# A change to a kernel

A Trainium2 kernel in Tile for eight cores. Each change is traced through the code before it is run; then its result is given, and at the end why.

## The inputs

From the reference program:

~~~python
D_MODEL = 2048
BATCH = 1
SEQ = 256
DEPTH = 2
N_MIXERS = 2
N_SSM_LAYERS = (DEPTH + 1) // 2
N_ATTN_LAYERS = DEPTH // 2
SSM_EXPAND = 2
D_INNER = SSM_EXPAND * D_MODEL
SSM_HEAD_DIM = 64
SSM_HEADS = D_INNER // SSM_HEAD_DIM
SSM_GROUPS = 8
SSM_STATE = 128
CONV_WIDTH = 4
CHUNK = 128
CONV_DIM = D_INNER + 2 * SSM_GROUPS * SSM_STATE
IN_PROJ_DIM = D_INNER + CONV_DIM + SSM_HEADS
ATTN_GROUPS = ((128, 1), (512, 4), (2048, 16))
N_ATTN_GROUPS = len(ATTN_GROUPS)
HEADS_PER_GROUP = 16
ATTN_HEAD_DIM = 64
ATTN_WIDTH = HEADS_PER_GROUP * ATTN_HEAD_DIM
QKV_DIM = 3 * N_ATTN_GROUPS * ATTN_WIDTH
D_FF = 4 * D_MODEL
EPS = 1e-5
kernel_name = "hybrid_ssd_dilated_alibi_trunk"
_drawn_inputs = setup_float32
def setup_float32(seed: int = 0) -> dict:
    key = jax.random.key(0)
    ks = jax.random.split(key, 20)
    f32 = jnp.float32
    nS, nA, L = N_SSM_LAYERS, N_ATTN_LAYERS, DEPTH
    def normal(k, shape, scale):
        return jax.random.normal(k, shape, f32) * scale
    x = jax.random.normal(ks[0], (BATCH, SEQ, D_MODEL), f32)
    norm_mix = 1.0 + normal(ks[1], (L, D_MODEL), 0.02)
    norm_mlp = 1.0 + normal(ks[2], (L, D_MODEL), 0.02)
    ssm_w_in = normal(ks[3], (nS, D_MODEL, IN_PROJ_DIM), D_MODEL ** -0.5)
    ssm_conv_w = normal(ks[4], (nS, CONV_WIDTH, CONV_DIM), CONV_WIDTH ** -0.5)
    ssm_conv_b = normal(ks[5], (nS, CONV_DIM), 0.02)
    dt0 = jnp.exp(jax.random.uniform(ks[6], (nS, SSM_HEADS), f32,
                                     math.log(1e-3), math.log(1e-1)))
    ssm_dt_bias = dt0 + jnp.log(-jnp.expm1(-dt0))
    ssm_a_log = jnp.log(jax.random.uniform(ks[7], (nS, SSM_HEADS), f32, 1.0, 16.0))
    ssm_d = 1.0 + normal(ks[8], (nS, SSM_HEADS), 0.02)
    ssm_norm_w = 1.0 + normal(ks[9], (nS, D_INNER), 0.02)
    ssm_w_out = normal(ks[10], (nS, D_INNER, D_MODEL), D_INNER ** -0.5)
    attn_w_qkv = normal(ks[11], (nA, D_MODEL, QKV_DIM), D_MODEL ** -0.5)
    attn_w_o = normal(ks[12], (nA, ATTN_WIDTH, D_MODEL), ATTN_WIDTH ** -0.5)
    mlp_w1 = normal(ks[13], (L, D_MODEL, D_FF), D_MODEL ** -0.5)
    mlp_w2 = normal(ks[14], (L, D_FF, D_MODEL), D_FF ** -0.5)
    final_norm = 1.0 + normal(ks[15], (D_MODEL,), 0.02)
    return {"x": x, "norm_mix": norm_mix, "norm_mlp": norm_mlp,
            "ssm_w_in": ssm_w_in, "ssm_conv_w": ssm_conv_w, "ssm_conv_b": ssm_conv_b,
            "ssm_dt_bias": ssm_dt_bias, "ssm_a_log": ssm_a_log, "ssm_d": ssm_d,
            "ssm_norm_w": ssm_norm_w, "ssm_w_out": ssm_w_out,
            "attn_w_qkv": attn_w_qkv, "attn_w_o": attn_w_o,
            "mlp_w1": mlp_w1, "mlp_w2": mlp_w2, "final_norm": final_norm}
def setup_float32(seed=0):
    import zlib
    import numpy as np
    out = dict(_drawn_inputs(seed))
    spreads = {}
    factors = {'norm_mlp': 2.763, 'ssm_d': 5.63, 'ssm_norm_w': 3.545, 'final_norm': 2.749}
    for name, (base, spread) in spreads.items():
        noise = np.random.default_rng([zlib.crc32(name.encode()), seed]).standard_normal(out[name].shape)
        drawn = base * np.exp(spread * noise) if base else spread * noise
        out[name] = __import__('jax').numpy.asarray(drawn.astype(out[name].dtype))
    for name, factor in factors.items():
        out[name] = (out[name] * factor).astype(out[name].dtype)
    return out
def setup_inputs():
    return {k: jnp.asarray(v).astype(jnp.bfloat16) for k, v in setup_float32(0).items()}
~~~

## The kernel

This version passes the check below. Parts that the changes do not touch are left out, as marked.

~~~python
import numpy as np
import ml_dtypes
from concourse import mybir, bass
BF = mybir.dt.bfloat16
F32 = mybir.dt.float32
I32 = mybir.dt.int32
ACT = mybir.ActivationFunctionType
ALU = mybir.AluOpType
AX = mybir.AxisListType
CORES = ("core_a", "core_b", "hbm")
EPS = 1e-5
NEG = -1e30
DEPTH = 3
def input_shard_spec():
    return {
        "ssm_w_out": (None, CORES, None),
        "attn_w_o": (None, CORES, None),
        "mlp_w1": (None, None, CORES),
        "mlp_w2": (None, CORES, None),
    }
def _consts():
    i = np.arange(128)
    ident = np.eye(128)
# ... lines 24 to 44 left out
def kernel(tc, ins, outs):
    nc = tc.nc
    PS = bass.MemoryType.PSUM
# ... lines 48 to 53 left out
    with ExitStack() as es:
        P = es.enter_context(tc.tile_pool(name="p", bufs=1))
        W = es.enter_context(tc.tile_pool(name="w", bufs=1))
        T = es.enter_context(tc.tile_pool(name="t", bufs=2))
        ACC = es.enter_context(tc.tile_pool(name="acc", bufs=6, space=PS))
        SM = es.enter_context(tc.tile_pool(name="sm", bufs=2, space=PS))
        es.enter_context(nc.allow_low_precision("bf16 kernel"))
        ET = mybir.EngineType
        es.enter_context(tc.manual_schedule(engines={ET.PE, ET.Activation, ET.DVE, ET.SP}))
        def acc(shape, dt=F32, nm="acc"):
            return ACC.tile(shape, dt, name=nm, tag="acc")
        def sm(shape, dt=F32, nm="sm"):
            return SM.tile(shape, dt, name=nm, tag="sm")
        xf = []
        for h in range(2):
            t = W.tile([128, 2048], BF, name=f"xf{h}", tag=f"w2_3_{h}")
# ... lines 70 to 72 left out
        vn = P.tile([128, 128], BF, name="vn")
        vec = P.tile([128, 128], BF, name="vec")
        nc.vector.memset(vn[:], 0.0)
        nc.vector.memset(vec[:], 0.0)
        epst = P.tile([128, 1], F32, name="epst")
# ... lines 78 to 82 left out
        cm = P.tile([128, 528], BF, name="cm")
        aq.dma_start(out=cm[:], in_=d_main[:, :])
        ident, uincl, lstrict, meanm, sel = (cm[:, 0:128], cm[:, 128:256], cm[:, 256:384], cm[:, 384:512], cm[:, 512:528])
        aq.dma_start(out=vn[0:32, :], in_=ins["norm_mix"].rearrange("l (m p) -> (l m) p", p=128))
        warm = P.tile([128, 1], F32, name="warm")
        nc.scalar.activation(warm[:], epst[:], ACT.Sqrt)
        expd = P.tile([8, 512], BF, name="expd")
        hv = P.tile([128, 16], BF, name="hv")
# ... lines 91 to 102 left out
        dsk = P.tile([8, 1], BF, name="dsk")
# ... lines 104 to 107 left out
        def wload(out, in_):
            d = nc.sync.dma_start(out=out, in_=in_)
            while gate:
                tc.add_manual_dep(d.ins, gate.pop().ins.name,
                                  mybir.DependencyInfo(mybir.DependencyClass.Sync, mybir.DependencyReason.DATA), reason="after exchange")
            if len(chain) >= DEPTH:
                tc.add_manual_dep(d.ins, chain[-DEPTH].ins.name,
                                  mybir.DependencyInfo(mybir.DependencyClass.Sync, mybir.DependencyReason.DATA), reason="queue depth")
            chain.append(d)
        def wtile(tag, shape):
            return W.tile(shape, BF, name=tag, tag=tag)
        def kview(ap):
            return ap.rearrange("(k p) c -> p k c", p=128)
        wx = []
        for q in range(4):
            t = wtile(f"s{q}", [128, 4, 512])
            wload(out=t[:], in_=kview(win[0, q * 512:(q + 1) * 512, bass.ds(pid * 512 + 4096, 512)]))
            wx.append(t)
            if q == 0:
                nc.sync.dma_start(out=xf[1][:], in_=ins["x"][0, 128:256, :])
        wdt = wtile("wdt", [128, 16, 8])
        wload(out=wdt[:], in_=kview(win[0, :, bass.ds(pid * 8 + 10240, 8)]))
        wbc = []
        for b in range(2):
            t = wtile(f"bc{b}", [128, 16, 128])
            wload(out=t[:], in_=kview(win[0, :, bass.ds(pid * 128 + 8192 + b * 1024, 128)]))
            wbc.append(t)
        xo = W.tile([32, 2048], BF, name="xo", tag="w2_2_1")
        nc.sync.dma_start(out=xo[:], in_=ins["x"][0].rearrange("(h t) f -> h t f", h=2)[:, bass.ds(pid * 16, 16), :])
        wz = []
        for q in range(4):
            t = wtile(f"s{4 + q}", [128, 4, 512])
            wload(out=t[:], in_=kview(win[0, q * 512:(q + 1) * 512, bass.ds(pid * 512, 512)]))
            wz.append(t)
        wout = []
        for n in range(4):
            t = wtile(f"wo{n}", [128, 4, 512])
            wload(out=t[:], in_=kview(ins["ssm_w_out"][0, :, n * 512:(n + 1) * 512]))
            wout.append(t)
        def load_mlp(l, w1, w2):
            for fh in range(2):
                for q in range(4):
                    t = wtile(f"w1_{fh}_{q}", [128, 4, 512])
                    w1[fh][q] = t
                    wload(out=t[:], in_=kview(ins["mlp_w1"][l, q * 512:(q + 1) * 512, fh * 512:(fh + 1) * 512]))
                    yield 1
            for n in range(4):
                for q in range(2):
                    t = wtile(f"w2_{n}_{q}", [128, 4, 512])
                    w2[n][q] = t
                    wload(out=t[:], in_=kview(ins["mlp_w2"][l, q * 512:(q + 1) * 512, n * 512:(n + 1) * 512]))
                    yield 1
        rsb = [P.tile([128, 2048], BF, name=f"rsb{h}") for h in range(2)]
        agb = [P.tile([128, 8, 256], BF, name=f"agb{h}") for h in range(2)]
        shared = [t[:] for t in rsb + agb]
        cc = es.enter_context(tc.collective(replica_groups=[list(range(8))], shared_outs=shared, sems=24))
        sems = list(cc.sems)
        def do_ag(h, src):
            s = sems.pop(0)
            inc = cc.remote_dma_broadcast_einops(agb[h][:], src[:], remote_sem=s, repeat="R p f -> S p R f")
            cc.wait_inc(s, inc, acquire=[agb[h][:]])
        def do_rs2(h, c, src, cut=1024):
            s = sems.pop(0)
            cs = slice(cut, 2048) if c else slice(0, cut)
            inc = cc.remote_dma_broadcast_einops(rsb[h][:, cs], src[:, cs], remote_sem=s, rearrange="R (S a) f -> S (R a) f")
            cc.wait_inc(s, inc, acquire=[rsb[h][:, cs]])
        def do_rs(h, src):
            s = sems.pop(0)
            inc = cc.remote_dma_broadcast_einops(rsb[h][:], src[:], remote_sem=s, rearrange="R (S a) f -> S (R a) f")
            cc.wait_inc(s, inc, acquire=[rsb[h][:]])
        def rsqrt(out, ms, scale, n, tg):
            v = T.tile([128, n], F32, name="rv", tag="rv" + tg)
            nc.scalar.activation(v[:], ms, ACT.Sqrt, scale=scale, bias=epst[:])
            nc.vector.reciprocal(out, v[:])
        def rsqrt_dve(out, ms, scale, n, tg, fill=None):
            v = T.tile([128, n], F32, name="rv", tag="rv" + tg)
            w = T.tile([128, n], F32, name="rw", tag="rw" + tg)
            nc.vector.tensor_scalar(v[:], ms, scale, EPS, op0=ALU.mult, op1=ALU.add)
            nc.vector.tensor_scalar(out.bitcast(I32), v[:].bitcast(I32), -0.5, 1597463007.0, op0=ALU.mult, op1=ALU.add)
            step = (lambda: next(fill, None)) if fill is not None else (lambda: None)
            step()
            for _ in range(2):
                nc.vector.scalar_tensor_tensor(w[:], out, -0.5, out, op0=ALU.mult, op1=ALU.mult)
                step()
                nc.vector.tensor_tensor(w[:], w[:], v[:], op=ALU.mult)
                step()
                nc.vector.scalar_tensor_tensor(out, w[:], 1.5, out, op0=ALU.add, op1=ALU.mult)
        dgx = []
        def xin(h):
            jk = T.tile([128, 2048], BF, name="jk", tag="y4", bufs=2)
            ss = T.tile([128, 4], F32, name="ss")
            for c in range(2):
                ca, cb = c * 1024, c * 1024 + 512
                nc.scalar.activation(jk[:, ca:ca + 512], xf[h][:, ca:ca + 512], ACT.Square, accum_out=ss[:, 2 * c:2 * c + 1])
                nc.vector.scalar_tensor_tensor(jk[:, cb:cb + 512], xf[h][:, cb:cb + 512], 1.0, xf[h][:, cb:cb + 512],
                                               op0=ALU.mult, op1=ALU.mult, accum_out=ss[:, 2 * c + 1:2 * c + 2])
            st = T.tile([128, 1], F32, name="st")
            nc.vector.tensor_reduce(st[:], ss[:], axis=AX.X, op=ALU.add)
            r0 = T.tile([128, 1], F32, name="r0")
            rsqrt(r0[:], st[:], 1.0 / 2048, 1, f"x{h}")
            d = T.tile([128, 128], BF, name="dgx")
            nc.vector.tensor_scalar(d[:], ident, r0[:], None, op0=ALU.mult)
            dgx.append(d)
        def preload(func):
            nc.scalar.activation(warm[:], epst[:], func)
        def xtrans(h):
            for i in range(8):
                pt = acc([128, 2, 128], nm="pt")
                for k in range(2):
                    c = i * 2 + k
                    nc.tensor.matmul(pt[:, k], lhsT=xf[h][:, c * 128:(c + 1) * 128], rhs=dgx[h][:], start=True, stop=True)
                dst = agb[h][:].rearrange("p a b -> p (a b)")[:, i * 256:(i + 1) * 256].rearrange("p (k t) -> p k t", k=2)
                if i % 2 == 0:
                    nc.vector.tensor_tensor(dst, pt[:], vt[:, i * 2:i * 2 + 2].unsqueeze(2).broadcast_to([128, 2, 128]), op=ALU.mult)
                else:
                    for k in range(2):
                        nc.scalar.activation(dst[:, k], pt[:, k], ACT.Copy, scale=vt[:, i * 2 + k:i * 2 + k + 1])
        def warmup(n):
            pw_ = sm([128, 128], F32, "pwarm")
            for _ in range(n):
                nc.tensor.matmul(pw_[:], lhsT=vec0[:], rhs=vec0[:], start=True, stop=True)
        vec0 = P.tile([128, 128], BF, name="vec0")
# ... lines 230 to 232 left out
        vt = P.tile([128, 128], F32, name="vt")
# ... lines 234 to 238 left out
        xT = P.tile([128, 2, 16, 16], F32, name="xT")
        def xown():
            px = acc([128, 16, 32], nm="px")
            for m in range(16):
                nc.tensor.matmul(px[:, m, :], lhsT=xo[:, m * 128:(m + 1) * 128], rhs=cm[0:32, 0:32], start=True, stop=True)
            for h in range(2):
                nc.vector.tensor_copy(xT[:, h], px[:, :, h * 16:(h + 1) * 16])
        NS = [None, None]
        LAST = [None, None]
        def norm1q(h):
            sq = T.tile([128, 16, 16], BF, name="sq", tag=f"sq{h}", bufs=1)
            nc.scalar.activation(sq[:], xT[:, h], ACT.Square)
            NS[h] = [sq, None]
        def norm1g(h, g0):
            gx = T.tile([128, 16, 16], F32, name="gx", tag=f"gx{h}", bufs=1)
            nc.vector.tensor_tensor(gx[:], xT[:, h], vt[:, g0:g0 + 16].unsqueeze(2).broadcast_to([128, 16, 16]), op=ALU.mult)
            NS[h][1] = gx
        def norm1s(h):
            sq, _ = NS[h]
            sqs = T.tile([128, 16], BF, name="sqs", tag=f"sqs{h}", bufs=1)
            nc.vector.tensor_reduce(sqs[:], sq[:].rearrange("p m t -> p t m"), axis=AX.X, op=ALU.add)
            NS[h][0] = sqs
        def norm2(h, f):
            sqs, gx = NS[h]
            pst = sm([128, 16], F32, "pst")
            nc.tensor.matmul(pst[:], lhsT=meanm, rhs=sqs[:], start=True, stop=True)
            r = T.tile([128, 16], F32, name="r", tag=f"r{h}")
            f(r[:], pst[:], 1.0, 16, f"n{h}")
            hm = T.tile([128, 256], BF, name="hm", tag=f"hm{h}", bufs=1)
            LAST[0] = nc.vector.tensor_tensor(hm[:].rearrange("p (m t) -> p m t", m=16), gx[:], r[:].unsqueeze(1).broadcast_to([128, 16, 16]), op=ALU.mult)
            return hm
        def hk0(h, k):
            return agb[h][:].rearrange("p a b -> p (a b)")[:, k * 128:(k + 1) * 128]
        def hk(h, k):
            return agb[h][:, :, k * 16:(k + 1) * 16]
        ngA = P.tile([128, 8], F32, name="ngA")
        dch = P.tile([128, 4], F32, name="dch")
        dgD = P.tile([128, 4, 128], BF, name="dgD")
        dgW = wtile("dgb", [128, 24, 128])
# ... lines 278 to 296 left out
        uT = P.tile([128, 6, 260], BF, name="uT")
        nc.vector.memset(uT[:, :, 0:4], 0.0)
        state = P.tile([128, 512], BF, name="state")
        def b3(ap, n, m):
            return ap.unsqueeze(2).broadcast_to([128, n, m])
        R = [{}, {}]
        def dt2(h):
# ... lines 304 to 307 left out
            d0 = T.tile([128, 8], F32, name="d0")
            nc.vector.tensor_tensor(d0[:], pdt[:], hv[:, 0:8], op=ALU.add)
            dt = r["dt"] = T.tile([128, 8], F32, name="dt")
            nc.scalar.activation(dt[:], d0[:], ACT.Softplus)
            a = T.tile([128, 8], F32, name="a")
            nc.vector.tensor_tensor(a[:], dt[:], ngA[:], op=ALU.mult)
            ah = r["ah"] = T.tile([128, 8], BF, name="ah")
            nc.vector.tensor_copy(ah[:], a[:])
            al = r["al"] = T.tile([128, 8], BF, name="al")
            nc.vector.tensor_tensor(al[:], a[:], ah[:], op=ALU.subtract)
        def dt3(h):
# ... lines 319 to 325 left out
            ec = r["ec"] = T.tile([128, 16], F32, name="ec")
            nc.scalar.activation(ec[:], pc[:], ACT.Exp)
            aU = r["aU"] = T.tile([128, 2, 8, 128], BF, name="aU", tag="y4", bufs=2)
# ... lines 329 to 331 left out
        def dt4(h):
            r = R[h]
            LT = r["LT"] = T.tile([128, 8, 128], BF, name="LT", tag="b2", bufs=5)
            for g in range(2):
                pl = acc([128, 4, 128], nm="pl")
                for v in range(2):
                    nc.tensor.matmul(pl[:], lhsT=lstrict, rhs=r["aU"][:, v, g * 4:(g + 1) * 4, :], start=v == 0, stop=v == 1)
                nc.scalar.activation(LT[:, g * 4:(g + 1) * 4], pl[:], ACT.Exp)
        def s1x(h):
            o = 4 + h * 128
            pxx = acc([128, 4, 128], nm="pxx")
            for k in range(16):
                for m in range(4):
                    nc.tensor.matmul(pxx[:, m], lhsT=wx[k // 4][:, k % 4, m * 128:(m + 1) * 128], rhs=hk0(h, k),
                                     start=(k == 0 and m == 0), stop=k == 15, skip_group_check=True)
                    yield 1
            nc.scalar.activation(uT[:, 0:4, o:o + 128], pxx[:], ACT.Copy)
        def s1bc(h):
            o = 4 + h * 128
            pbc = acc([128, 2, 128], nm="pbc")
            for b in range(2):
                for k in range(16):
                    nc.tensor.matmul(pbc[:, b], lhsT=wbc[b][:, k, :], rhs=hk0(h, k),
                                     start=(k == 0 and b == 0), stop=k == 15, skip_group_check=True)
                    yield 1
            nc.vector.tensor_copy(uT[:, 4:6, o:o + 128], pbc[:])
        def s1z(h):
            r = R[h]
            pz = acc([128, 4, 128], nm="pz")
            for k in range(16):
                for m in range(4):
                    nc.tensor.matmul(pz[:, m], lhsT=wz[k // 4][:, k % 4, m * 128:(m + 1) * 128], rhs=hk0(h, k),
                                     start=(k == 0 and m == 0), stop=k == 15, skip_group_check=True)
                    yield 1
            zs = r["zs"] = T.tile([128, 4, 128], BF, name="zs", tag="b1", bufs=6)
            nc.scalar.activation(zs[:], pz[:], ACT.Silu)
        def conv(h):
            o = 4 + h * 128
            xs = R[h]["xs"] = T.tile([128, 6, 128], BF, name="xs")
            for g, ms in enumerate(((4, 5), (0, 1, 2, 3))):
                pcv = acc([128, 4, 128], nm="pcv")
                for i, m in enumerate(ms):
                    for t in range(4):
                        nc.tensor.matmul(pcv[:, i], lhsT=dgW[:, t * 6 + m, :], rhs=uT[:, m, o - 3 + t:o + 125 + t],
                                         start=t == 0, stop=t == 3)
                for i, m in enumerate(ms):
                    nc.scalar.activation(xs[:, m], pcv[:, i], ACT.Silu, bias=vt[:, 104 + m:105 + m])
        def ssd1(h):
# ... lines 380 to 383 left out
            cbm = T.tile([128, 128], BF, name="cbm")
            nc.vector.tensor_tensor(cbm[:], pcb[:], uincl, op=ALU.mult)
            M = r["M"] = T.tile([128, 8, 128], BF, name="M", tag="b2", bufs=5)
# ... lines 387 to 390 left out
            if h == 0:
                nc.tensor.transpose(pxt[:, 4], xs[:, 4], ident)
                btk = r["btk"] = T.tile([128, 128], BF, name="btk", tag="b1", bufs=6)
                nc.scalar.copy(btk[:], pxt[:, 4])
            xdt = r["xdt"] = T.tile([128, 512], BF, name="xdt", tag="b1", bufs=6)
            nc.vector.tensor_tensor(xdt[:].rearrange("p (j d) -> p j d", j=8), pxt[:, 0:4].rearrange("p m (j d) -> p (m j) d", d=64),
                                    b3(dt[:], 8, 64), op=ALU.mult)
        def ssd2(h):
            r = R[h]
            xs, ec, M, xdt = r["xs"], r["ec"], r["M"], r["xdt"]
            py = acc([128, 512], nm="py")
            for m in range(4):
                nc.tensor.matmul(py[:, m * 128:(m + 1) * 128], lhsT=xs[:, m], rhs=dgD[:, m, :], start=m == 0, stop=False, skip_group_check=True)
            for j in range(8):
                nc.tensor.matmul(py[:, j * 64:(j + 1) * 64], lhsT=M[:, j, :], rhs=xdt[:, j * 64:(j + 1) * 64], start=False, stop=True, skip_group_check=True)
            ygb = r["ygb"] = T.tile([128, 512], BF, name="ygb", tag="b1", bufs=6)
            if h == 0:
                nc.vector.tensor_copy(ygb[:], py[:])
            else:
                po = acc([128, 512], nm="poff")
                nc.tensor.matmul(po[:], lhsT=xs[:, 5], rhs=state[:], start=True, stop=True)
                t1 = T.tile([128, 512], F32, name="t1", tag="f3", bufs=2)
                nc.vector.tensor_tensor(t1[:].rearrange("p (j d) -> p j d", j=8), po[:].rearrange("p (j d) -> p j d", j=8),
                                        b3(ec[:, 0:8], 8, 64), op=ALU.mult)
                nc.vector.tensor_tensor(ygb[:], t1[:], py[:], op=ALU.add)
        def ssd_state1(h):
            r = R[h]
            xdd = r["xdd"] = T.tile([128, 512], BF, name="xdd", tag="b1", bufs=6)
            nc.vector.tensor_tensor(xdd[:].rearrange("p (j d) -> p j d", j=8), r["xdt"][:].rearrange("p (j d) -> p j d", j=8),
                                    b3(r["ec"][:, 8:16], 8, 64), op=ALU.mult)
        def ssd_state2(h):
            r = R[h]
            pst = acc([128, 512], nm="pstt")
            nc.tensor.matmul(pst[:], lhsT=r["btk"][:], rhs=r["xdd"][:], start=True, stop=True)
            nc.scalar.copy(state[:], pst[:])
        def ssd3(h):
            for _ in ssd3_gen(h):
                pass
        def ssd3_gen(h):
            r = R[h]
            pyt = sm([128, 4, 128], BF, "pyt")
            for m in range(4):
                nc.tensor.transpose(pyt[:, m], r["ygb"][:, m * 128:(m + 1) * 128], ident)
            yT = r["yT"] = T.tile([128, 4, 128], BF, name="yT", tag="b1", bufs=6)
            for m in range(4):
                nc.vector.scalar_tensor_tensor(yT[:, m], pyt[:, m], vt[:, 110 + m:111 + m], r["zs"][:, m], op0=ALU.mult, op1=ALU.mult)
                if m % 2:
                    yield
            yg = T.tile([128, 4, 128], F32, name="yg", tag="f3", bufs=2)
            nc.vector.tensor_tensor(yg[:], pyt[:], r["zs"][:], op=ALU.mult)
            ysq = r["ysq"] = T.tile([128, 4, 128], BF, name="ysq", tag="b1", bufs=6)
            nc.scalar.activation(ysq[:], yg[:], ACT.Square)
        def ystat(h):
            r = R[h]
            pss = sm([128, 1], F32, "pss")
            for m in range(4):
                nc.tensor.matmul(pss[:], lhsT=r["ysq"][:, m], rhs=meanm[:, 0:1], start=m == 0, stop=m == 3)
            ry = r["ry"] = T.tile([128, 1], F32, name="ry")
            (rsqrt if h else rsqrt_dve)(ry[:], pss[:], 4.0, 1, f"y{h}")
        def lastblock(lhs, rhs, nk, dst, scale=None):
            for c in range(2):
                pw = acc([128, 256], nm="pw")
                for k in range(nk):
                    nc.tensor.matmul(pw[:], lhsT=lhs(k), rhs=rhs(k, slice(c * 256, (c + 1) * 256)), start=k == 0, stop=k == nk - 1)
                    yield 2
                evac(c, dst[:, c * 256:(c + 1) * 256], pw[:], scale() if scale else None)
        def evac(n, dst, src, scale=None):
            if n % 2:
                if scale is None:
                    i = nc.vector.tensor_copy(dst, src)
                else:
                    i = nc.vector.tensor_scalar(dst, src, scale, None, op0=ALU.mult)
            else:
                if scale is None:
                    i = nc.scalar.copy(dst, src)
                else:
                    i = nc.scalar.activation(dst, src, ACT.Copy, scale=scale)
            LAST[n % 2] = i
        def outp(h):
            r = R[h]
            ys = T.tile([128, 2048], BF, name="ys", tag="y4", bufs=2)
            pws = []
            for n in range(3):
                pw = acc([128, 512], nm="pw")
                for k in range(4):
                    nc.tensor.matmul(pw[:], lhsT=r["yT"][:, k], rhs=wout[n][:, k, :], start=k == 0, stop=k == 3)
                    yield 4
                pws.append(pw)
                if n == 2 * h:
                    ystat(h)
                if n == 1 + h:
                    for i in range(2):
                        evac(i, ys[:, i * 512:(i + 1) * 512], pws[i][:], r["ry"][:])
                    do_rs2(h, 0, ys)
                if n == 2:
                    evac(n, ys[:, n * 512:(n + 1) * 512], pw[:], r["ry"][:])
            yield from lastblock(lambda k: r["yT"][:, k], lambda k, cs: wout[3][:, k, cs], 4, ys[:, 1536:2048], lambda: r["ry"][:])
            do_rs2(h, 1, ys)
        def fold(h):
            pf = acc([128, 16, 16], nm="pf")
            for m in range(16):
                nc.tensor.matmul(pf[:, m], lhsT=rsb[h][:, m * 128:(m + 1) * 128], rhs=sel, start=True, stop=True)
            nc.vector.tensor_tensor(xT[:, h], xT[:, h], pf[:], op=ALU.add)
        def step1(h, g0):
            fold(h)
            norm1q(h)
            norm1g(h, g0)
            norm1s(h)
        def step2(h, f=None):
            do_ag(h, norm2(h, f or rsqrt))
        def mlp1(h, w1):
            aT = R[h]["aT"] = T.tile([128, 8, 128], BF, name="aT", tag="b2", bufs=5)
            for fh in range(2):
                pa = acc([128, 4, 128], nm="pa")
                for k in range(16):
                    for f in range(4):
                        nc.tensor.matmul(pa[:, f], lhsT=w1[fh][k // 4][:, k % 4, f * 128:(f + 1) * 128], rhs=hk(h, k),
                                         start=(k == 0 and f == 0), stop=k == 15, skip_group_check=True)
                        yield 1
                rl = T.tile([128, 4, 128], F32, name="rl", tag="f3", bufs=2)
                nc.scalar.activation(rl[:], pa[:], ACT.Relu)
                nc.vector.tensor_tensor(aT[:, fh * 4:(fh + 1) * 4], rl[:], rl[:], op=ALU.mult)
        def mlp2(h, w2, last=False):
            aT = R[h]["aT"]
            ys = T.tile([128, 2048], BF, name="ys", tag="y4", bufs=2)
            pws = [acc([128, 512], nm="pw") for _ in range(2)]
            for f in range(8):
                for n in range(2):
                    nc.tensor.matmul(pws[n][:], lhsT=aT[:, f], rhs=w2[n][f // 4][:, f % 4, :], start=f == 0, stop=f == 7)
                    yield 4
            for n in range(2):
                evac(n, ys[:, n * 512:(n + 1) * 512], pws[n][:])
            pw = acc([128, 512], nm="pw")
            for f in range(8):
                nc.tensor.matmul(pw[:], lhsT=aT[:, f], rhs=w2[2][f // 4][:, f % 4, :], start=f == 0, stop=f == 7)
                yield 4
            evac(2, ys[:, 1024:1536], pw[:])
            if last:
                do_rs2(h, 0, ys, 1536)
            yield from lastblock(lambda f: aT[:, f], lambda f, cs: w2[3][f // 4][:, f % 4, cs], 8, ys[:, 1536:2048])
            if last:
                do_rs2(h, 1, ys, 1536)
            else:
                do_rs(h, ys)
        kT = P.tile([128, 3, 256], BF, name="kT")
        vk = P.tile([128, 2, 3, 128], BF, name="vk")
        qp = [[P.tile([128, 3, 128], BF, name=f"qp{h}{e}") for e in range(2)] for h in range(2)]
        for h in range(2):
            nc.gpsimd.memset(qp[h][0][64:128], 0.0)
            nc.gpsimd.memset(qp[h][1][0:64], 0.0)
        w1a, w2a, w1b, w2b = ([[None] * 4 for _ in range(n)] for n in (2, 4, 2, 4))
        def prep_bias():
            for e in range(2):
                for g in range(3):
                    nc.vector.scalar_tensor_tensor(LD["bias"][:, e, g], LD["ca"][:, 0], slp[:, e * 3 + g:e * 3 + g + 1], LD["ca"][:, 1 + g], op0=ALU.mult, op1=ALU.add)
        AS = [{}, {}]
        def qkv_qk(h):
            for t in range(2):
                pq = acc([128, 3, 128], nm="pq")
                for g in range(3):
                    for k in range(16):
                        nc.tensor.matmul(pq[:, g], lhsT=wq[t * 3 + g][:, k, :], rhs=hk(h, k), start=k == 0, stop=k == 15)
                        yield 1
                if t == 0:
                    for e in range(2):
                        sl = slice(e * 64, e * 64 + 64)
                        if e == 0:
                            nc.scalar.activation(qp[h][e][sl], pq[sl], ACT.Copy, scale=0.125)
                        else:
                            nc.vector.tensor_scalar(qp[h][e][sl], pq[sl], 0.125, None, op0=ALU.mult)
                else:
                    nc.vector.tensor_copy(kT[:, :, h * 128:(h + 1) * 128], pq[:])
        def qkv_v(h):
            pv_ = acc([128, 3, 128], nm="pvv")
            for g in range(3):
                for k in range(16):
                    nc.tensor.matmul(pv_[:, g], lhsT=wq[6 + g][:, k, :], rhs=hk(h, k), start=k == 0, stop=k == 15)
                    yield 1
            vT = AS[h]["vT"] = T.tile([128, 3, 128], BF, name="vT", tag="b2", bufs=5)
            (nc.vector.tensor_copy if h else nc.scalar.copy)(vT[:], pv_[:])
        def vtrans(h):
            pvt = sm([128, 3, 128], BF, "pvt")
            for g in range(3):
                nc.tensor.transpose(pvt[:, g], AS[h]["vT"][:, g], ident)
            nc.scalar.copy(vk[:, h], pvt[:])
        def score(h, e):
            for _ in score_gen(h, e):
                pass
        def score_gen(h, e):
            nk = 128 * (h + 1)
            sb = T.tile([128, 3, nk], F32, name="sb", tag="f3", bufs=2)
            mx = T.tile([128, 3], F32, name="mx")
            pscs = []
            ptile = [acc([128, 2, nk], nm="psc"), acc([128, 1, nk], nm="psc")]
            for g in range(3):
                psc = ptile[g // 2][:, g % 2]
                nc.tensor.matmul(psc, lhsT=qp[h][e][:, g], rhs=kT[:, g, 0:nk], start=True, stop=True)
                pscs.append(psc)
            for g in range(3):
                nc.vector.tensor_tensor_reduce(sb[:, g], pscs[g], LD["bias"][:, e, g, 256 - nk:256], scale=1.0, scalar=3.0 * NEG,
                                               op0=ALU.add, op1=ALU.max, accum_out=mx[:, g:g + 1])
                yield
            nm = T.tile([128, 1], F32, name="nm")
            nc.vector.tensor_reduce(nm[:], mx[:], axis=AX.X, op=ALU.max, negate=True)
            yield
            pe = T.tile([128, 3, nk], BF, name="pe", tag="b2", bufs=5)
            den = T.tile([128, 1], F32, name="den")
            nc.scalar.activation(pe[:], sb[:], ACT.Exp, bias=nm[:], accum_out=den[:])
            AS[h][e] = pe, den
        def ptrans(h, e):
            pe, rd = AS[h][e]
            nb = 3 * (h + 1)
            ppt = acc([128, nb, 128], BF, nm="ppt")
            pef = pe[:].rearrange("p g k -> p (g k)")
            for b in range(nb):
                nc.tensor.transpose(ppt[:, b], pef[:, b * 128:(b + 1) * 128], ident)
            pT = T.tile([128, nb, 128], BF, name="pT", tag="b2", bufs=5)
            evac(e, pT[:], ppt[:])
            AS[h][e] = pT, rd
        def pval(h):
            nb = 3 * (h + 1)
            osb = AS[h]["o"] = T.tile([128, 128], BF, name="osb")
            for e in range(2):
                pT, den = AS[h][e]
                rd = T.tile([128, 1], F32, name="rd")
                nc.vector.reciprocal(rd[:], den[:])
                pov = sm([128, 64], F32, "pov")
                for b in range(nb):
                    g, kb = divmod(b, h + 1)
                    nc.tensor.matmul(pov[:], lhsT=pT[:, b], rhs=vk[:, kb, g, e * 64:(e + 1) * 64],
                                     start=b == 0, stop=b == nb - 1)
                nc.vector.tensor_scalar(osb[:, e * 64:(e + 1) * 64], pov[:], rd[:], None, op0=ALU.mult)
        def otrans(h):
            pot = sm([128, 128], BF, "pot")
            nc.tensor.transpose(pot[:], AS[h]["o"][:], ident)
            oT = AS[h]["oT"] = T.tile([128, 128], BF, name="oT")
            nc.vector.tensor_copy(oT[:], pot[:])
        def wop(h):
            ys = T.tile([128, 2048], BF, name="ys", tag="y4", bufs=2)
            for n in range(3):
                pw = acc([128, 512], nm="pw")
                nc.tensor.matmul(pw[:], lhsT=AS[h]["oT"][:], rhs=LD["wo"][:, n, :], start=True, stop=True)
                evac(n, ys[:, n * 512:(n + 1) * 512], pw[:])
            for _ in lastblock(lambda k: AS[h]["oT"][:], lambda k, cs: LD["wo"][:, 3, cs], 1, ys[:, 1536:2048]):
                pass
            do_rs(h, ys)
        FN = [{}, {}]
        def fin_fold(h, c):
            f = FN[h]
            if c == 0:
                f["sq"] = T.tile([128, 16, 16], BF, name="sq", tag=f"sq{h}", bufs=1)
                f["gx"] = T.tile([128, 16, 16], BF, name="gxb", tag=f"hm{h}", bufs=1)
                f["ft"] = T.tile([16, 2048], BF, name="ft", tag="y4", bufs=2)
                f["pst"] = sm([16, 1], F32, "pst")
                f["pft"] = []
            m0, m1 = (12, 16) if c else (0, 12)
            n = m1 - m0
            pf = acc([128, n, 16], nm="pf")
            for i in range(n):
                m = m0 + i
                nc.tensor.matmul(pf[:, i], lhsT=rsb[h][:, m * 128:(m + 1) * 128], rhs=sel, start=True, stop=True)
            nc.vector.tensor_tensor(xT[:, h, m0:m1], xT[:, h, m0:m1], pf[:], op=ALU.add)
            nc.scalar.activation(f["sq"][:, m0:m1], xT[:, h, m0:m1], ACT.Square)
            nc.vector.tensor_tensor(f["gx"][:, m0:m1], xT[:, h, m0:m1], vt[:, 64 + m0:64 + m1].unsqueeze(2).broadcast_to([128, n, 16]), op=ALU.mult)
        def fin_stat(h, c):
            f = FN[h]
            for m in range(*((12, 16) if c else (0, 12))):
                nc.tensor.matmul(f["pst"][:], lhsT=f["sq"][:, m], rhs=meanm[:, 0:1], start=m == 0, stop=m == 15)
            if c:
                v = T.tile([16, 1], F32, name="fv")
                nc.scalar.activation(v[:], f["pst"][:], ACT.Sqrt, bias=epst[0:16])
                r = f["r"] = T.tile([16, 1], F32, name="fr")
                nc.vector.reciprocal(r[:], v[:])
        def fin_trans(h, g):
            f = FN[h]
            pft = acc([16, 4, 128], nm="pft")
            for i in range(4):
                nc.tensor.matmul(pft[:, i], lhsT=f["gx"][:, g * 4 + i], rhs=ident, start=True, stop=True)
            f["pft"].append(pft)
        def fin_out(h):
            f = FN[h]
            fin = agb[h][:].rearrange("p a b -> p (a b)")
            for g in range(4):
                evac(g, f["ft"][:, g * 512:(g + 1) * 512], f["pft"][g][:].rearrange("p a b -> p (a b)"), f["r"][:])
                if g:
                    cs = slice(0 if g == 1 else g * 512, (g + 1) * 512)
                    s = sems.pop(0)
                    inc = cc.remote_dma_broadcast_einops(fin[:, cs], f["ft"][:, cs], remote_sem=s, repeat="R p f -> S (R p) f")
                    cc.wait_inc(s, inc, acquire=[fin[:, cs]])
                    nc.sync.dma_start(out=outs[0][0, h * 128:(h + 1) * 128, cs], in_=fin[:, cs])
        wq = []
        slp = P.tile([128, 6], F32, name="slp")
        LD = {}
        def load_attn():
            ca = LD["ca"] = T.tile([128, 4, 256], BF, name="ca", tag="b2", bufs=5)
            wload(out=ca[:], in_=d_attn[:, :].rearrange("p (a b) -> p a b", a=4))
            nc.sync.dma_start(out=slp[:], in_=d_slope[bass.ds(pid, 1), :].broadcast_to([128, 6]))
            LD["bias"] = W.tile([128, 2, 3, 256], F32, name="bias", tag="dgb")
            qd = ins["attn_w_qkv"]
            QT = [f"s{i}" for i in range(8)] + ["wq8"]
            for b in range(9):
                t = wtile(QT[b], [128, 16, 128])
                wq.append(t)
                for q in range(2):
                    wload(out=t[:, q * 8:(q + 1) * 8], in_=kview(qd[0, q * 1024:(q + 1) * 1024, bass.ds(pid * 128 + b * 1024, 128)]))
                    yield 1
            LD["wo"] = wtile("wo0", [128, 4, 512])
            wload(out=LD["wo"][:], in_=ins["attn_w_o"][0].rearrange("p (n c) -> p n c", n=4))
            yield 1
        def gl(g, n=None):
            gate.extend([i for i in LAST if i is not None])
            run(g, n)
        def run(g, n=None):
            c = 0
            for u in g:
                c += u or 0
                if n is not None and c >= n:
                    return
        def chain_gens(*gs):
            for g in gs:
                yield from g
        xa, bca, za = s1x(0), s1bc(0), s1z(0)
        xb, bcb, zb = s1x(1), s1bc(1), s1z(1)
# ... lines 714 to 781 left out
        lb = load_mlp(1, w1b, w2b)
# ... lines 783 to 793 left out
        step2(1)
        gl(lb, 5)
        run(qa)
        run(va, 10)
# ... lines 798 to 810 left out
        wop(0)
        gl(lb, 2)
        run(qb)
        preload(ACT.Sqrt)
        run(vb, 4)
        step1(0, 48)
# ... lines 817 to 819 left out
        score(1, 0)
        gl(lb, 4)
        run(vb, 12)
        score(1, 1)
        run(vb)
        ma, mb = chain_gens(mlp1(0, w1b), mlp2(0, w2b, True)), chain_gens(mlp1(1, w1b), mlp2(1, w2b, True))
        run(ma, 20)
        vtrans(1)
        ptrans(1, 0)
        run(ma, 12)
        ptrans(1, 1)
        run(ma, 12)
        pval(1)
        run(ma, 8)
        otrans(1)
        run(ma, 8)
        wop(1)
        gl(lb)
        run(ma, 46)
        step1(1, 48)
        run(ma, 26)
        step2(1)
        run(ma)
        run(mb, 50)
        fin_fold(0, 0)
        fin_fold(0, 1)
        run(mb, 20)
        for g in range(4):
            fin_trans(0, g)
        fin_stat(0, 0)
        fin_stat(0, 1)
        fin_out(0)
        run(mb)
        fin_fold(1, 0)
        for g in range(3):
            fin_trans(1, g)
        fin_stat(1, 0)
        fin_fold(1, 1)
        fin_stat(1, 1)
        fin_trans(1, 3)
        fin_out(1)
~~~

## The check

Each version is built for the chip and then run in the instruction-level simulator with its race detector on. The run must end, and the outputs must be finite and agree with the reference within bounds. A version can fail by a data race, a semaphore race, a deadlock, NaN or inf, wrong values, a read of memory that it has not written, or a refusal by the build. The simulator fills memory that was never written with NaN and refuses most reads of bytes that still belong to an earlier tile. Tile gives a tile its slot at its first write; tiles of one tag take their slots in the order in which the code first writes them, while other ready work may be reordered; a deadlock over slots is found when the kernel is built.

## Change 1, to the kernel above

~~~diff
--- before.py
+++ after.py
@@ -166,11 +166,13 @@
             s = sems.pop(0)
             inc = cc.remote_dma_broadcast_einops(agb[h][:], src[:], remote_sem=s, repeat="R p f -> S p R f")
             cc.wait_inc(s, inc, acquire=[agb[h][:]])
-        def do_rs2(h, c, src, cut=1024):
+        def do_rsp(h, c0, c1, src):
             s = sems.pop(0)
-            cs = slice(cut, 2048) if c else slice(0, cut)
+            cs = slice(c0, c1)
             inc = cc.remote_dma_broadcast_einops(rsb[h][:, cs], src[:, cs], remote_sem=s, rearrange="R (S a) f -> S (R a) f")
             cc.wait_inc(s, inc, acquire=[rsb[h][:, cs]])
+        def do_rs2(h, c, src):
+            do_rsp(h, c * 1024, (c + 1) * 1024, src)
         def do_rs(h, src):
             s = sems.pop(0)
             inc = cc.remote_dma_broadcast_einops(rsb[h][:], src[:], remote_sem=s, rearrange="R (S a) f -> S (R a) f")
@@ -447,13 +449,15 @@
                 nc.tensor.matmul(pss[:], lhsT=r["ysq"][:, m], rhs=meanm[:, 0:1], start=m == 0, stop=m == 3)
             ry = r["ry"] = T.tile([128, 1], F32, name="ry")
             (rsqrt if h else rsqrt_dve)(ry[:], pss[:], 4.0, 1, f"y{h}")
-        def lastblock(lhs, rhs, nk, dst, scale=None):
-            for c in range(2):
-                pw = acc([128, 256], nm="pw")
+        def lastblock(lhs, rhs, nk, dst, scale=None, cuts=(0, 256, 512)):
+            for c in range(len(cuts) - 1):
+                cs = slice(cuts[c], cuts[c + 1])
+                n = cuts[c + 1] - cuts[c]
+                pw = acc([128, n], nm="pw")
                 for k in range(nk):
-                    nc.tensor.matmul(pw[:], lhsT=lhs(k), rhs=rhs(k, slice(c * 256, (c + 1) * 256)), start=k == 0, stop=k == nk - 1)
-                    yield 2
-                evac(c, dst[:, c * 256:(c + 1) * 256], pw[:], scale() if scale else None)
+                    nc.tensor.matmul(pw[:], lhsT=lhs(k), rhs=rhs(k, cs), start=k == 0, stop=k == nk - 1)
+                    yield n // 128
+                evac(c, dst[:, cs], pw[:], scale() if scale else None)
         def evac(n, dst, src, scale=None):
             if n % 2:
                 if scale is None:
@@ -520,17 +524,23 @@
                     yield 4
             for n in range(2):
                 evac(n, ys[:, n * 512:(n + 1) * 512], pws[n][:])
+            if last:
+                do_rsp(h, 0, 1024, ys)
             pw = acc([128, 512], nm="pw")
             for f in range(8):
                 nc.tensor.matmul(pw[:], lhsT=aT[:, f], rhs=w2[2][f // 4][:, f % 4, :], start=f == 0, stop=f == 7)
                 yield 4
             evac(2, ys[:, 1024:1536], pw[:])
+            lhs, rhs = lambda f: aT[:, f], lambda f, cs: w2[3][f // 4][:, f % 4, cs]
             if last:
-                do_rs2(h, 0, ys, 1536)
-            yield from lastblock(lambda f: aT[:, f], lambda f, cs: w2[3][f // 4][:, f % 4, cs], 8, ys[:, 1536:2048])
-            if last:
-                do_rs2(h, 1, ys, 1536)
+                lb = lastblock(lhs, rhs, 8, ys[:, 1536:2048], cuts=(0, 256, 384, 512))
+                for i, u in enumerate(lb):
+                    if i == 8:
+                        do_rsp(h, 1024, 1792, ys)
+                    yield u
+                do_rsp(h, 1792, 2048, ys)
             else:
+                yield from lastblock(lhs, rhs, 8, ys[:, 1536:2048])
                 do_rs(h, ys)
         kT = P.tile([128, 3, 256], BF, name="kT")
         vk = P.tile([128, 2, 3, 128], BF, name="vk")
@@ -635,49 +645,63 @@
                 pass
             do_rs(h, ys)
         FN = [{}, {}]
-        def fin_fold(h, c):
+        zt = P.tile([128, 8 * 272], BF, name="zt")
+        ztv = zt[:].rearrange("p (g c) -> p g c", c=272)[:, :, 0:256].rearrange("p g (i c) -> p g i c", c=128)[:, :, :, 0:16]
+        nc.gpsimd.memset(zt[:], 0.0)
+        def fin_fold(h, m0, m1):
             f = FN[h]
-            if c == 0:
-                f["sq"] = T.tile([128, 16, 16], BF, name="sq", tag=f"sq{h}", bufs=1)
-                f["gx"] = T.tile([128, 16, 16], BF, name="gxb", tag=f"hm{h}", bufs=1)
-                f["ft"] = T.tile([16, 2048], BF, name="ft", tag="y4", bufs=2)
-                f["pst"] = sm([16, 1], F32, "pst")
-                f["pft"] = []
-            m0, m1 = (12, 16) if c else (0, 12)
+            if m0 == 0:
+                f["pst"] = sm([128, 1], F32, "pst")
+                f["pft"] = [acc([128, 128], nm="pft") for _ in range(2)]
             n = m1 - m0
             pf = acc([128, n, 16], nm="pf")
             for i in range(n):
                 m = m0 + i
                 nc.tensor.matmul(pf[:, i], lhsT=rsb[h][:, m * 128:(m + 1) * 128], rhs=sel, start=True, stop=True)
             nc.vector.tensor_tensor(xT[:, h, m0:m1], xT[:, h, m0:m1], pf[:], op=ALU.add)
-            nc.scalar.activation(f["sq"][:, m0:m1], xT[:, h, m0:m1], ACT.Square)
-            nc.vector.tensor_tensor(f["gx"][:, m0:m1], xT[:, h, m0:m1], vt[:, 64 + m0:64 + m1].unsqueeze(2).broadcast_to([128, n, 16]), op=ALU.mult)
-        def fin_stat(h, c):
+            xs = xT[:, h, m0:m1]
+            if n == 2:
+                sq = f["sq"] = T.tile([128, 2, 8, 16], BF, name="sq", tag=f"sq{h}", bufs=1)
+                for i in range(2):
+                    nc.scalar.activation(sq[:, i], xs[:, i].unsqueeze(1).broadcast_to([128, 8, 16]), ACT.Square)
+            else:
+                sq = T.tile([128, 16, 16], BF, name="sq", tag=f"sq{h}", bufs=1)
+                nc.scalar.activation(sq[:, m0:m1], xs, ACT.Square)
+            g2 = lambda ap: ap.rearrange("p (g i) t -> p g i t", i=2)
+            nc.vector.tensor_tensor(ztv[:, m0 // 2:m1 // 2], g2(xT[:, h, m0:m1]),
+                                    g2(vt[:, 64 + m0:64 + m1].unsqueeze(2).broadcast_to([128, n, 16])), op=ALU.mult)
+            if n > 2:
+                sqs = T.tile([128, 16], BF, name="sqs", tag=f"sqs{h}", bufs=1)
+                nc.vector.tensor_reduce(sqs[:], sq[:, m0:m1].rearrange("p m t -> p t m"), axis=AX.X, op=ALU.add)
+                sqb = f["sq"] = T.tile([128, 1, 8, 16], BF, name="sqb")
+                nc.vector.tensor_copy(sqb[:, 0], sqs[:].unsqueeze(1).broadcast_to([128, 8, 16]))
+        def fin_stat(h, m0, m1):
             f = FN[h]
-            for m in range(*((12, 16) if c else (0, 12))):
-                nc.tensor.matmul(f["pst"][:], lhsT=f["sq"][:, m], rhs=meanm[:, 0:1], start=m == 0, stop=m == 15)
-            if c:
-                v = T.tile([16, 1], F32, name="fv")
-                nc.scalar.activation(v[:], f["pst"][:], ACT.Sqrt, bias=epst[0:16])
-                r = f["r"] = T.tile([16, 1], F32, name="fr")
+            n = 2 if m1 - m0 == 2 else 1
+            for i in range(n):
+                nc.tensor.matmul(f["pst"][:], lhsT=f["sq"][:, i].rearrange("p a t -> p (a t)"), rhs=meanm[:, 0:1],
+                                 start=m0 == 0, stop=m1 == 16 and i == n - 1)
+            if m1 == 16:
+                v = T.tile([128, 1], F32, name="fv")
+                nc.scalar.activation(v[:], f["pst"][:], ACT.Sqrt, bias=epst[:])
+                r = f["r"] = T.tile([128, 1], F32, name="fr")
                 nc.vector.reciprocal(r[:], v[:])
-        def fin_trans(h, g):
+        def fin_trans(h, m0, m1):
             f = FN[h]
-            pft = acc([16, 4, 128], nm="pft")
-            for i in range(4):
-                nc.tensor.matmul(pft[:, i], lhsT=f["gx"][:, g * 4 + i], rhs=ident, start=True, stop=True)
-            f["pft"].append(pft)
+            for m in range(m0, m1):
+                nc.tensor.matmul(f["pft"][m % 2][:], lhsT=zt[:, m * 128 + (m // 2) * 16:][:, 0:128], rhs=ident, start=m < 2, stop=m >= 14)
         def fin_out(h):
             f = FN[h]
-            fin = agb[h][:].rearrange("p a b -> p (a b)")
-            for g in range(4):
-                evac(g, f["ft"][:, g * 512:(g + 1) * 512], f["pft"][g][:].rearrange("p a b -> p (a b)"), f["r"][:])
-                if g:
-                    cs = slice(0 if g == 1 else g * 512, (g + 1) * 512)
-                    s = sems.pop(0)
-                    inc = cc.remote_dma_broadcast_einops(fin[:, cs], f["ft"][:, cs], remote_sem=s, repeat="R p f -> S (R p) f")
-                    cc.wait_inc(s, inc, acquire=[fin[:, cs]])
-                    nc.sync.dma_start(out=outs[0][0, h * 128:(h + 1) * 128, cs], in_=fin[:, cs])
+            ft = T.tile([128, 256], BF, name="ft", tag=f"hm{h}", bufs=1)
+            for i in range(2):
+                evac(i, ft[:, i * 128:(i + 1) * 128], f["pft"][i][:], f["r"][:])
+            ov = outs[0][0, h * 128:(h + 1) * 128].rearrange("(R t) (g c) -> g t R c", t=16, c=256)
+            for j in range(2):
+                ps = slice(j * 64, (j + 1) * 64)
+                s = sems.pop(0)
+                inc = cc.remote_dma_broadcast_einops(agb[h][ps], ft[ps], remote_sem=s, repeat="R p f -> S p R f")
+                cc.wait_inc(s, inc, acquire=[agb[h][ps]])
+                nc.sync.dma_start(out=ov[j * 4:(j + 1) * 4], in_=agb[h][ps].rearrange("(g t) R c -> g t R c", t=16))
         wq = []
         slp = P.tile([128, 6], F32, name="slp")
         LD = {}
@@ -841,20 +865,14 @@
         step2(1)
         run(ma)
         run(mb, 50)
-        fin_fold(0, 0)
-        fin_fold(0, 1)
+        fin_fold(0, 0, 16)
         run(mb, 20)
-        for g in range(4):
-            fin_trans(0, g)
-        fin_stat(0, 0)
-        fin_stat(0, 1)
+        fin_trans(0, 0, 16)
+        fin_stat(0, 0, 16)
         fin_out(0)
         run(mb)
-        fin_fold(1, 0)
-        for g in range(3):
-            fin_trans(1, g)
-        fin_stat(1, 0)
-        fin_fold(1, 1)
-        fin_stat(1, 1)
-        fin_trans(1, 3)
+        for m0, m1 in ((0, 8), (8, 14), (14, 16)):
+            fin_fold(1, m0, m1)
+            fin_stat(1, m0, m1)
+            fin_trans(1, m0, m1)
         fin_out(1)
~~~

### Trace

**Step 1. The diff by hunk.**
- `do_rs2` loses `cut` and calls the new `do_rsp(h, c0, c1, src)`. It touches `rsb[h]` column ranges and one semaphore per call.
- `lastblock` gains `cuts`. Its PSUM tiles in tag `acc` are [128, n], and `evac` gets the parity c.
- `mlp2` with `last` sends three pieces (0:1024, 1024:1792, 1792:2048).
- `zt` [128, 2176] BF is new in pool `p`, with view `ztv` and a `gpsimd.memset`.
- `fin_fold`, `fin_stat` and `fin_trans` take (h, m0, m1). `pst` is [128, 1] in `sm`, two `pft` [128, 128] are in `acc`, and `sqb` is new in `t`.
- `fin_out` uses `ft` [128, 256] in tag `hm{h}`, two broadcasts into `agb[h]`, and two output DMAs.
- The tail calls one range for half 0 and three ranges for half 1.

**Step 2. `do_rsp` and `mlp2`.** Does each piece go out after its columns are written?
- `evac(0)` and `evac(1)` fill 0:1024 before `do_rsp(h, 0, 1024, ys)`. `evac(2)` fills 1024:1536.
- `lastblock` with cuts 0, 256, 384, 512 yields 8 times per block. At i == 8 the generator has passed block 0's `evac(0, ...)`, so 1536:1792 is traced, and `do_rsp(h, 1024, 1792, ys)` comes after it.
- The last piece, 1792:2048, follows blocks 1 and 2.
- Yield counts are 256//128 = 2 and 128//128 = 1, so the last block still sums to 16 + 8 + 8 = 32. The interleave keeps its length.

The three ranges cover 0:2048 without overlap. `outp` still calls `do_rs2(h, 0|1, ys)`, meaning 0:1024 and 1024:2048, as with the old default cut.

**Step 3. Semaphores.** Does `sems=24` suffice?
- All-gathers: the printed `step2` and the left-out calls were already there and are unchanged.
- The last MLP goes from 2 to 3 per half, which adds 2. `fin_out` goes from 3 to 2 per half, which removes 2.

The net count is unchanged, and each exchange pops its own semaphore, so no two waits share one.

**Step 4. PSUM slots.** Can `acc` or `sm` run out?
- Half 0 first writes one `pf`, then two `pft`. `mb` holds one `pa`, or at most two or three `pw` tiles, at a time.
- Half 1 has two `pft` open while `pf` tiles come and go, and `mb` is finished by then. Three of six slots are in use.
- `pst` is one of two `sm` slots. No other `sm` tile is written between its start and its read.

The two `pft` groups interleave by parity m % 2. They are separate tiles, and PSUM tiles are padded to a bank, so each `start` clears only its own bank. `start=m < 2` and `stop=m >= 14` give one start and one stop per tile. No cycle appears.

**Step 5. Sum of squares.**
- Half 0, n = 16: `sq` is [128, 16, 16], `sqs` reduces over m, and `sqb` repeats it eight times as [128, 1, 8, 16]. `fin_stat` issues one matmul with start and stop both true.
- Half 1: (0, 8) starts, (8, 14) adds, and (14, 16) goes through n == 2 with two matmuls, the second with `stop`.
- lhsT columns are a*16 + t, so `pst` row (a, t) holds token t's mean square for every a.

Each tile in tag `sq1` is read only over the columns written in that call. Nothing unwritten is read.

**Step 6. Layout of `zt`.** Where does block m = 2g + i sit?
- `ztv` takes 272-column groups, the first 256 columns as i times 128, and the first 16 of each. Data starts at 272g + 128i: m = 0 at 0, m = 1 at 128, m = 2 at 272, m = 7 at 944, m = 15 at 1904 + 128 = 2032.
- The memset zeroes the rest, and later folds rewrite only those 16-column patches. So all of `zt` is written before any read.

**Step 7. Window in `fin_trans`.** The line reads `lhsT=zt[:, m * 128 + (m // 2) * 16:][:, 0:128]`.
- Start for m = 0 is 0; m = 1, 128; m = 2, 256 + 16 = 272; m = 7, 896 + 48 = 944; m = 15, 1920 + 112 = 2032.
- The end for m = 15 is 2160, within 2176, so there is no access out of bounds.

Each window begins exactly at its data, so the data is in window columns 0:16 for every m. The Trainium skill's TensorE page gives a matmul as `lhsT.T @ rhs`, so column j of lhsT becomes output partition j. All blocks therefore land on partitions 0:16.

Does anything else fill partitions 16:128? The m = 2 window is 272:400. The next data is at 400, outside it. The m = 3 window is 400:528, and the next data is at 544. Columns 16:128 are zeros in every window, so partitions 16:128 of both `pft` are 0.

The accumulation runs through g = 0..7, so partition t of `pft[i]` holds the sum of eight different feature blocks.

**Step 8. What the consumer expects.** `fin_out` stores with `agb[h][ps].rearrange("(g t) R c -> g t R c", t=16)` into `ov[j * 4:(j + 1) * 4]`, where `ov` is "(R t) (g c) -> g t R c" with c = 256.
- Partition g*16 + t must hold features g*256 to g*256 + 255. Partition 16, for instance, must be g = 1, t = 0.
- After step 7 it is zero, so output columns 256:2048 become zero.
- Columns 0:256 hold the sum over eight blocks.

The scale `r` is finite, because `pst` is filled on all 128 rows and `epst` is added. The result is finite and grossly wrong.

**Step 9. Exchange and operands.**
- Partitions 0:64 and 64:128 of `agb[h]` go on separate semaphores, and each output DMA reads only its half after `acquire`.
- `ft` reuses `hm{h}`, whose earlier tile was sent by `do_ag`. Tile's release waits for its accessors.
- `agb[h]` is last read by `mlp1(h)`. Half 0's readers end before the first fold, and half 1's are in `mb`, finished before its `fin_out`.
- For ACT, DVE and PE every new operand is SBUF or PSUM in a legal role, and the `gpsimd.memset` target is SBUF.

**Step 10. Space.** Growth is `zt` 4352 B plus `sqb` 2 × 256 = 512 B.
- Printed tags: pool `w` 133376. Pool `p` is about 37.7 KB with `zt`. Pool `t` is about 42.4 KB with 32 B padding.
- The sum is about 213.4 KB, or about 212.5 KB unpadded, against 212992 B. The Trainium skill calls that limit approximate ("≈208 KiB").

Left-out lines may hold more tiles. The total cannot be formed exactly, so a refusal for space remains possible but is not established.

**Step 11. Weighing.** The window fault is certain on every schedule: seven eighths of the output columns would be zero. A build refusal for space would come earlier, but it rests on unseen lines and an approximate limit. The forecast is finite, wrong values.

Verdict before the run: it gives wrong values (chance of passing: 3 in 100).

### Result

The version was refused by the build.

~~~text
ValueError: Not enough space for pool "t" with 41.375 kb per partition, max_allocated=0 in MemoryType.SB. There was 40.78125 kb per partition left
Pool allocated at kernel.py:65
~~~

## Trying a fix

Step 10 left this refusal open; the message settles it. Pool `t` needs 41.375 kb, 42368 B, while 40.78125 kb, 41760 B, is left: 608 B short. The change adds 4352 B to `p` through `zt` and 512 B to `t` through two `sqb` buffers, 4864 B in all, so the earlier kernel had 4256 B spare. A repair must free at least 608 B. Slot `dgb` in `w` has 6144 B, and its tile `bias` is last read in `score(1, 1)`, so `zt` can be first written there afterwards. Shrinking `sqb` alone frees too little. The layout fault of step 7 is real: windows must start at `m * 128`. The output DMA also splits SBUF partitions over two dimensions, which the Trainium skill's DMA page says mis-addresses.

~~~diff
--- before.py
+++ after.py
@@ -646,7 +646,4 @@
             do_rs(h, ys)
         FN = [{}, {}]
-        zt = P.tile([128, 8 * 272], BF, name="zt")
-        ztv = zt[:].rearrange("p (g c) -> p g c", c=272)[:, :, 0:256].rearrange("p g (i c) -> p g i c", c=128)[:, :, :, 0:16]
-        nc.gpsimd.memset(zt[:], 0.0)
         def fin_fold(h, m0, m1):
             f = FN[h]
@@ -690,5 +687,5 @@
             f = FN[h]
             for m in range(m0, m1):
-                nc.tensor.matmul(f["pft"][m % 2][:], lhsT=zt[:, m * 128 + (m // 2) * 16:][:, 0:128], rhs=ident, start=m < 2, stop=m >= 14)
+                nc.tensor.matmul(f["pft"][m % 2][:], lhsT=zt[:, m * 128:(m + 1) * 128], rhs=ident, start=m < 2, stop=m >= 14)
         def fin_out(h):
             f = FN[h]
@@ -702,5 +699,6 @@
                 inc = cc.remote_dma_broadcast_einops(agb[h][ps], ft[ps], remote_sem=s, repeat="R p f -> S p R f")
                 cc.wait_inc(s, inc, acquire=[agb[h][ps]])
-                nc.sync.dma_start(out=ov[j * 4:(j + 1) * 4], in_=agb[h][ps].rearrange("(g t) R c -> g t R c", t=16))
+                for g in range(j * 4, (j + 1) * 4):
+                    nc.sync.dma_start(out=ov[g], in_=agb[h][g * 16:(g + 1) * 16])
         wq = []
         slp = P.tile([128, 6], F32, name="slp")
@@ -846,4 +844,7 @@
         run(vb, 12)
         score(1, 1)
+        zt = W.tile([128, 8 * 272], BF, name="zt", tag="dgb")
+        ztv = zt[:].rearrange("p (g c) -> p g c", c=272)[:, :, 0:256].rearrange("p g (i c) -> p g i c", c=128)[:, :, :, 0:16]
+        nc.gpsimd.memset(zt[:], 0.0)
         run(vb)
         ma, mb = chain_gens(mlp1(0, w1b), mlp2(0, w2b, True)), chain_gens(mlp1(1, w1b), mlp2(1, w2b, True))
~~~

Moving `zt` returns 4352 B against the 608 B missing, leaving 3744 B, and `dgb` keeps its 6144 B. No printed line reads `bias` after the new memset. Window `m` now holds block `m` at column 16 * (m // 2) and zeros elsewhere, so each block reaches its own partitions. Each output DMA moves 16 partitions in matching shapes. The new risks are the slot wait on Pool and the half-partition broadcast, which has not run before; both look sound. Chance of passing: 85 in 100.

The patched version passed the check.

The run confirms that the patched version fits, ends and gives values within bounds; it was not run on a chip. The patch cures the fault and keeps the change's split folds and sends. It gives up an early clearing of `zt`, whose memset now waits for the last read of `bias`, and issues 16 output DMAs instead of 4. No run tested the window line or the DMA split alone.

## Why change 1 failed

The message shows the deciding rule: the pools share one partition's space, and pool `t` gets only what the others leave. Each tag takes its buffers times its largest tile, so a persistent tile in `P` counts for the whole kernel. The spare room of the earlier kernel had protected these lines; `zt` alone is 96 B more than it, while `sqb` alone would have fitted. `ft` and `sq` stay within the 512 B that their tags had.

The second fault is the window of step 7, which the refusal hid. By `lhsT.T @ rhs`, a block's column inside its window is its output partition, so the window must start 16g columns before the data at 272g + 128i, at 256g + 128i.

On a chip. The build refuses this version, so no program exists and nothing reaches a chip.

The trace in hindsight. Step 10 had the cause and let it go: "so a refusal for space remains possible but is not established". Its parts were good: "about 42.4 KB" for `t` is the message's figure, and the padded sum of 213.4 KB already exceeded 212992 B. Left-out lines could only add tiles, so a lower bound above the limit pointed to refusal. The unpadded 212.5 KB should not have softened it, since SBUF allocation is padded.

Step 11 then ranked a run-time fault above a build refusal that is met first. Its reason, that the refusal "rests on unseen lines", was false, since the printed tiles alone exceeded the limit; its forecast of finite, wrong values was false too.

Steps 6 and 7 hold from the code, and step 8 does so as far as the output DMA reads the partitions its view names, though the faulty window itself never ran. The patched version starts the windows at `m * 128`, which spreads the eight groups over the 128 partitions, and its values agree. Step 9 passed the output DMA without asking about its split partition dimension; whether the check would object to it is not shown.

To carry over. When a change adds tiles to a nearly full SBUF, add the pools up with padding; if the printed tiles alone exceed the limit, forecast a refusal by the build, because unseen tiles only add. Rank it before any wrong values found further on.
